# A change to a kernel

A Trainium2 kernel in Tile. Each change is traced through the code before it is run; then its result is given, and at the end why.

## The inputs

From the reference program:

~~~python
D_MODEL = 1024
BATCH = 1
SEQ = 2048
DEPTH = 1
MIX_WIDTH = D_MODEL
CONV_WIDTH = MIX_WIDTH // 2
SGU_WIDTH = MIX_WIDTH - CONV_WIDTH
HEAD_DIM = 64
CONV_HEADS = CONV_WIDTH // HEAD_DIM
SGU_HEADS = SGU_WIDTH // HEAD_DIM
CONV_K = 3
CHUNK = 128
IN_COLS = 3 * CONV_WIDTH + 2 * SGU_WIDTH
D_FF = ((8 * D_MODEL // 3 + 255) // 256) * 256
N_MOD = 6
EPS = 1e-6
kernel_name = "hybrid_shortconv_chunked_sgu_adaln"
_first_inputs = setup_inputs
_narrow_inputs = setup_inputs
_drawn_inputs = setup_inputs
def setup_inputs(seed: int = 0) -> dict:
    key = jax.random.key(seed)
    ks = jax.random.split(key, 20)
    f32 = jnp.float32
    nrm = lambda k, shape, scale: jax.random.normal(k, shape, f32) * scale
    gain = lambda k, shape: 1.0 + 0.02 * jax.random.normal(k, shape, f32)
    return {
        "x": nrm(ks[0], (BATCH, SEQ, D_MODEL), 1.0),
        "c": nrm(ks[1], (BATCH, D_MODEL), 1.0),
        "w_mod": nrm(ks[2], (DEPTH, D_MODEL, N_MOD * D_MODEL), D_MODEL ** -0.5),
        "b_mod": nrm(ks[3], (DEPTH, N_MOD * D_MODEL), 0.01),
        "norm_mix": gain(ks[4], (DEPTH, D_MODEL)),
        "w_in": nrm(ks[5], (DEPTH, D_MODEL, IN_COLS), D_MODEL ** -0.5),
        "conv_w": nrm(ks[6], (DEPTH, CONV_K, CONV_WIDTH), CONV_K ** -0.5),
        "v_norm": gain(ks[7], (DEPTH, SGU_WIDTH)),
        "w_s": nrm(ks[8], (DEPTH, SGU_HEADS, CHUNK, CHUNK), CHUNK ** -0.5),
        "b_s": gain(ks[9], (DEPTH, SGU_HEADS, CHUNK)),
        "out_norm_a": gain(ks[10], (DEPTH, CONV_WIDTH)),
        "out_norm_b": gain(ks[11], (DEPTH, SGU_WIDTH)),
        "w_out": nrm(ks[12], (DEPTH, MIX_WIDTH, D_MODEL), MIX_WIDTH ** -0.5),
        "norm_ffn": gain(ks[13], (DEPTH, D_MODEL)),
        "w_up": nrm(ks[14], (DEPTH, D_MODEL, 2 * D_FF), D_MODEL ** -0.5),
        "w_down": nrm(ks[15], (DEPTH, D_FF, D_MODEL), D_FF ** -0.5),
        "norm_final": gain(ks[16], (D_MODEL,)),
    }
def setup_inputs(seed=0):
    import zlib
    import numpy as np
    out = dict(_first_inputs(seed))
    spreads = {}
    factors = {'b_mod': 3.433,
     'norm_mix': 3.884,
     'v_norm': 8.0,
     'b_s': 8.0,
     'out_norm_a': 7.032,
     'out_norm_b': 7.067,
     'norm_ffn': 4.388,
     'norm_final': 2.906}
    for name, (base, spread) in spreads.items():
        noise = np.random.default_rng([zlib.crc32(name.encode()), seed]).standard_normal(out[name].shape)
        drawn = base * np.exp(spread * noise) if base else spread * noise
        out[name] = __import__('jax').numpy.asarray(drawn.astype(out[name].dtype))
    for name, factor in factors.items():
        out[name] = (out[name] * factor).astype(out[name].dtype)
    return out
def setup_inputs(seed=0):
    out = dict(_narrow_inputs(seed))
    wider = {'v_norm': 6.12, 'b_s': 4.27, 'out_norm_a': 3.33, 'out_norm_b': 3.36, 'norm_final': 3.24}
    for name, times in wider.items():
        mean = out[name].mean()
        out[name] = (mean + times * (out[name] - mean)).astype(out[name].dtype)
    return out
def setup_inputs(seed=0):
    import zlib
    import numpy as np
    out = dict(_drawn_inputs(seed))
    spreads = {}
    factors = {}
    for name, (base, spread) in spreads.items():
        noise = np.random.default_rng([zlib.crc32(name.encode()), seed]).standard_normal(out[name].shape)
        drawn = base * np.exp(spread * noise) if base else spread * noise
        out[name] = __import__('jax').numpy.asarray(drawn.astype(out[name].dtype))
    for name, factor in factors.items():
        out[name] = (out[name] * factor).astype(out[name].dtype)
    return out
~~~

## The kernel

This version passes the check below.

~~~python
from contextlib import ExitStack, nullcontext
import concourse.bass as bass
import concourse.tile as tile
from concourse import mybir
from concourse.masks import make_identity
from concourse._compat import with_exitstack
F32 = mybir.dt.float32
F32R = mybir.dt.float32r
AF = mybir.ActivationFunctionType
ALU = mybir.AluOpType
P = 128
S = 2048
D = 1024
CW = 512
FF = 2816
HD = 64
NH = 8
Q = 512
NQ = S // Q
NB = 2
QB = NQ // NB
KT = D // P
CT = CW // P
NJ = FF // P
NPR = NJ // 2
EPS = 1e-6
HS = 0.375 ** 0.2
V_NMIX, V_NFFN, V_NFIN, V_ONA, V_ONB, V_CW, V_BMOD, V_BS = 0, 8, 16, 24, 28, 32, 44, 92
NVEC = 100
U_CONV, U_V, U_U, U_OUT, U_FF = 0, 12, 16, 20, 28
NU = U_FF + 3 * NJ
LEFT = {"P1": "A11", "P2": "A12", "P3": "S4", "P4": "A22", "P5": "S1", "P6": "S2", "P7": "S3"}
RIGHT = {"P1": "B11", "P2": "B21", "P3": "B22", "P4": "T4", "P5": "T1", "P6": "T2", "P7": "T3"}
RIGHTS = tuple(RIGHT.values())
@with_exitstack
def trunk_kernel(
    ctx: ExitStack,
    tc: tile.TileContext,
    xT: bass.AP,
    crow: bass.AP,
    wpair: bass.AP,
    wmodT: bass.AP,
    vecs: bass.AP,
    vnorm: bass.AP,
    wsT: bass.AP,
    wts: bass.AP,
    outT: bass.AP,
):
    nc = tc.nc
    const = ctx.enter_context(tc.tile_pool(name="const", bufs=1))
    pool = ctx.enter_context(tc.tile_pool(name="pool", bufs=1))
    psum = ctx.enter_context(tc.tile_pool(name="psum", bufs=8, space=bass.MemoryType.PSUM))
    gd = [{n: tc.dram_tile([P, NB, Q], F32, name=f"gd_{p}_{n}") for n in RIGHTS} for p in range(NPR)]
    sd = [tc.dram_tile([P, 4, 512], F32, name=f"sd_{p}") for p in range(NPR)]
    hd = [{n: tc.dram_tile([P, 4, Q], F32, name=f"hd_{b}_{n}") for n in RIGHTS} for b in range(NB)]
    xd = [[tc.dram_tile([P, 4, Q], F32, name=f"xd_{b}_{k}") for k in range(4)] for b in range(NB)]
    rd = [[tc.dram_tile([P, Q], F32, name=f"rd_{b}_{i}") for i in range(QB)] for b in range(NB)]
    def ps_tile(name):
        return psum.tile([P, Q], F32, tag="ps", name=name)
    def panel(name, shape, dt=F32R):
        return pool.tile(shape, dt, tag="panel", name=name, bufs=14)
    def xslot(name, shape, dt=F32):
        return pool.tile(shape, dt, tag="x", name=name, bufs=4)
    def wslot(name):
        return pool.tile([P, 2, 512], F32R, tag="w", name=name, bufs=6)
    def rawslot(name):
        return pool.tile([P, 1024], F32, tag="raw", name=name, bufs=4)
    def tmx(name):
        return pool.tile([P, Q + 2], F32, tag="t", name=name, bufs=17)
    def tmp(name):
        return tmx(name)[:, :Q]
    vec = const.tile([P, NVEC], F32, name="vec")
    ident = const.tile([P, P], F32, name="ident")
    ones_r = {n: const.tile([P, P], F32R, name=f"ones_{n}") for n in (D, CW)}
    for n, ones in ones_r.items():
        nc.vector.memset(ident, 1.0 / n)
        nc.vector.tensor_copy(ones, ident)
    ones_d = ones_r[D].bitcast(F32)
    eps_t = const.tile([P, 1], F32, name="eps_t")
    nc.vector.memset(eps_t, EPS * HS ** -2)
    make_identity(nc, ident)
    mod = const.tile([P, 48], F32, name="mod")
    gain = const.tile([P, 2, KT], F32, name="gain")
    halo = const.tile([P, CT, 2], F32, name="halo")
    nc.vector.memset(halo, 0.0)
    vn_b = const.tile([P, CW], F32, name="vn_b")
    def vcol(i):
        return vec[:, i:i + 1]
    def gcol(dt):
        return mod[:, 40 + dt:41 + dt]
    def rsqrt_into(r, ms, n):
        nc.scalar.activation(r, ms, AF.Abs_reciprocal_sqrt, bias=eps_t, scale=HS ** -2)
        y = tmp("y")[:, :n]
        a = tmp("a")[:, :n]
        nc.vector.tensor_mul(y, r, r)
        nc.vector.scalar_tensor_tensor(out=y, in0=ms, scalar=EPS, in1=y, op0=ALU.add, op1=ALU.mult)
        nc.vector.scalar_tensor_tensor(
            out=a, in0=y, scalar=-10.0 / 3.0 * HS ** 2, in1=y, op0=ALU.add, op1=ALU.mult
        )
        nc.vector.scalar_tensor_tensor(out=r, in0=a, scalar=5.0 * HS ** 4, in1=r, op0=ALU.add, op1=ALU.mult)
    def square_into(acc, src, first, add=None):
        if first:
            square = nc.scalar.activation(acc, src, AF.Square)
        else:
            sq = tmp("sq")[:, :src.shape[-1]]
            square = nc.scalar.activation(sq, src, AF.Square)
            (add or nc.vector).tensor_add(acc, acc, sq)
        return square.ins
    def rms_finish(ms, n, name):
        r = tmp(f"R_{name}")[:, :n]
        rsqrt_into(r, ms, n)
        return r
    def rms_sum(sums, name, add=None):
        total = sums[0]
        for t in sums[1:]:
            (add or nc.gpsimd).tensor_add(total, total, t)
        hi, lo = [pool.tile([P, Q + 2], F32R, tag="t", name=f"{k}_{name}", bufs=17)[:, :Q] for k in ("hi", "lo")]
        nc.scalar.copy(hi, total)
        nc.vector.tensor_sub(lo, total, hi.bitcast(F32))
        return hi, lo
    def rms_rows(halves, n, name):
        ms = ps_tile(f"ms_{name}")
        for k, h in enumerate(halves):
            nc.tensor.matmul(ms, ones_r[n], h, start=k == 0, stop=k == 1)
        return rms_finish(ms, Q, name)
    def split(dst, src, sub=None):
        nc.scalar.copy(dst[:, 0, :], src)
        (sub or nc.vector).tensor_sub(dst[:, 1, :], src, dst[:, 0, :].bitcast(F32))
    last = {}
    def load_raw(u, name):
        raw = rawslot(f"raw_{name}")
        last["load"] = nc.sync.dma_start(raw, wts[u]).ins
        return raw
    def halves(u, name, slot=None):
        raw = load_raw(u, name)
        out = []
        for k in range(2):
            w = (slot or wslot)(f"w_{name}_{k}")
            split(w, raw[:, k * 512:k * 512 + 512])
            out.append(w)
        return out
    def mm3(ps, l_hi, l_lo, r_hi, r_lo, start, stop, onto=False):
        nc.tensor.matmul(ps, l_hi, r_hi, start=start, stop=False, skip_group_check=onto)
        nc.tensor.matmul(ps, l_hi, r_lo, start=False, stop=False, skip_group_check=onto)
        nc.tensor.matmul(ps, l_lo, r_hi, start=False, stop=stop, skip_group_check=onto)
    def project(ps, ws, hq, kts=range(KT)):
        for kt in kts:
            w = ws[kt // 4]
            ksl = slice(kt % 4 * P, kt % 4 * P + P)
            mm3(ps, w[:, 0, ksl], w[:, 1, ksl], hq[kt][:, 0, :], hq[kt][:, 1, :], kt == 0, kt == KT - 1)
    cw = xslot("cw", [P, 2, D])
    cb = cw[:, 0, :]
    def add_bias(t):
        nc.vector.tensor_add(mod[:, t:t + 1], mod[:, t:t + 1], vcol(V_BMOD + t))
    def modulation(t, w):
        nc.vector.scalar_tensor_tensor(
            out=w, in0=w, scalar=1.0, in1=cb, op0=ALU.mult, op1=ALU.mult, accum_out=mod[:, t:t + 1]
        )
        add_bias(t)
    def gains(i, g0, kt):
        nc.vector.scalar_tensor_tensor(
            out=gain[:, i, kt:kt + 1], in0=mod[:, 24 * i + 8 + kt:24 * i + 9 + kt], scalar=1.0,
            in1=vcol(g0 + kt), op0=ALU.add, op1=ALU.mult,
        )
    todo = list(range(16, 48))
    def more_modulation(n):
        for _ in range(min(n, len(todo))):
            t = todo.pop(0)
            raw = rawslot(f"wm_{t}")
            nc.sync.dma_start(raw, wmodT[t - 16])
            modulation(t, raw)
            if 32 <= t < 40:
                gains(1, V_NFFN, t - 32)
    def scaled(dst, src, r, i, kt):
        nc.vector.scalar_tensor_tensor(
            out=dst, in0=src, scalar=gain[:, i, kt:kt + 1], in1=r, op0=ALU.mult, op1=ALU.mult
        )
    def shifted(h, u, i, kt):
        sh = mod[:, 24 * i + kt:24 * i + kt + 1]
        nc.scalar.activation(h[:, 0, :], u, AF.Identity, bias=sh)
        nc.vector.scalar_tensor_tensor(
            out=h[:, 1, :], in0=u, scalar=sh, in1=h[:, 0, :].bitcast(F32), op0=ALU.add, op1=ALU.subtract
        )
    def load_x(q):
        xs = []
        for kt in range(KT):
            xt = tmx(f"xin_{q}_{kt}")[:, :Q]
            nc.sync.dma_start(xt, xT[q, :, kt, :])
            xs.append(xt)
        return xs
    def x_squares(q, xs, add=None):
        acc = tmp(f"acc_sx_{q}")
        for kt in range(KT):
            square_into(acc, xs[kt], kt == 0, add)
        return acc
    def hi_lo_views(name, n):
        out = []
        for k in range(n // 2):
            t = panel(f"{name}_{k}", [P, 2, 2, Q])
            out += [t[:, 0], t[:, 1]]
        return out
    class Inputs:
        def __init__(self, q):
            self.q, self.h, self.t = q, [], None
        def add(self, src, r, kt, busy=False):
            if kt % 2 == 0:
                self.t = panel(f"h_{self.q}_{kt}", [P, 2, 2, Q])
            h = self.t[:, kt % 2]
            if busy:
                nc.gpsimd.tensor_mul(src, src, r)
                nc.scalar.activation(src, src, AF.Identity, bias=mod[:, kt:kt + 1], scale=gain[:, 0, kt:kt + 1])
                split(h, src)
            else:
                u = tmp(f"u_{self.q}_{kt}")
                scaled(u, src, r, 0, kt)
                shifted(h, u, 0, kt)
            self.h.append(h)
            return h
    class Conv:
        def __init__(self, b):
            self.b = b
            self.ya = None
            self.begun = set()
        def gate(self, ct, i, cg, hc, bg):
            b = self.b
            if self.ya is None:
                self.ya = [xslot(f"ya_{b}_{k}", [P, 4, Q]) for k in range(QB)]
                self.acc = [tmp(f"acc_sa_{b}_{k}") for k in range(QB)]
            cgs = tmp(f"cg_{b}_{ct}_{i}")
            nc.scalar.copy(cgs, cg)
            z = tmx(f"z_{b}_{ct}_{i}")
            nc.vector.tensor_copy(z[:, 0:2], halo[:, ct, :])
            nc.vector.tensor_mul(z[:, 2:], hc, cgs)
            nc.vector.tensor_copy(halo[:, ct, :], z[:, Q:Q + 2])
            t = tmp(f"cv_{b}_{ct}_{i}")
            nc.scalar.mul(t, z[:, 0:Q], vcol(V_CW + ct))
            for k in (1, 2):
                nc.vector.scalar_tensor_tensor(
                    out=t, in0=z[:, k:k + Q], scalar=vcol(V_CW + 4 * k + ct), in1=t,
                    op0=ALU.mult, op1=ALU.add,
                )
            y = self.ya[i][:, ct, :]
            nc.vector.tensor_mul(y, bg, t)
            square_into(self.acc[i], y, i not in self.begun)
            self.begun.add(i)
        def total(self):
            self.sums = [rms_sum([acc], f"a{self.b}_{i}") for i, acc in enumerate(self.acc)]
        def normalise(self, i):
            r = rms_rows(self.sums[i], CW, f"a{self.b}_{i}")
            for ct in range(CT):
                nc.vector.tensor_mul(self.ya[i][:, ct, :], self.ya[i][:, ct, :], r)
        def split(self, i):
            views = hi_lo_views(f"ya_{self.b}_{i}", CT)
            for ct in range(CT):
                scaled_split(views[ct], self.ya[i][:, ct, :], vcol(V_ONA + ct))
            return views
    def scaled_split(h, src, col):
        nc.scalar.mul(h[:, 0, :], src, col)
        nc.vector.scalar_tensor_tensor(
            out=h[:, 1, :], in0=src, scalar=col, in1=h[:, 0, :].bitcast(F32), op0=ALU.mult, op1=ALU.subtract
        )
    def token_rms(t, name):
        n = Q // P
        ms = pool.tile([P, n], F32, tag="ms", name=f"ms_{name}", bufs=1)
        for c in range(n):
            sq = tmp(f"sq_{name}")
            nc.scalar.activation(sq, t[:, c, :], AF.Square, accum_out=ms[:, c:c + 1])
        nc.vector.tensor_scalar_mul(ms, ms, 1.0 / CW)
        r = pool.tile([P, n], F32, tag="rt", name=f"rt_{name}", bufs=2)
        rsqrt_into(r, ms, n)
        return r
    def token_major(u0, hqs, outs, name, after=lambda kt: None):
        pss = [[ps_tile(f"{name}_{i}_{c}") for c in range(Q // P)] for i in range(len(hqs))]
        for kt in range(KT):
            if kt % 2 == 0:
                ws = halves(u0 + kt // 2, f"{name}_{kt // 2}")
            w = ws[kt % 2]
            for i, hq in enumerate(hqs):
                for c in range(Q // P):
                    csl = slice(c * P, c * P + P)
                    mm3(pss[i][c], hq[kt][:, 0, csl], hq[kt][:, 1, csl], w[:, 0, :], w[:, 1, :],
                        kt == 0, kt == KT - 1)
            after(kt)
        for i, out in enumerate(outs):
            for c in range(Q // P):
                nc.scalar.activation(out[:, c, :], pss[i][c], AF.Gelu_apprx_tanh)
    def spatial_gate(u, vn, ws_sb, name):
        for hp in range(NH // 2):
            ps = ps_tile(f"mx_{name}_{hp}").rearrange("p (h c d) -> p h c d", h=2, d=HD)
            for k in range(2):
                h = 2 * hp + k
                dsl = slice(h * HD, h * HD + HD)
                nc.tensor.matmul(ps[:, k], ws_sb[:, h * P:h * P + P], vn[:, :, dsl], start=True, stop=True)
            for k in range(2):
                h = 2 * hp + k
                dsl = slice(h * HD, h * HD + HD)
                nc.vector.scalar_tensor_tensor(
                    out=u[:, :, dsl], in0=ps[:, k], scalar=vcol(V_BS + h), in1=u[:, :, dsl],
                    op0=ALU.add, op1=ALU.mult,
                )
        r = token_rms(u, f"y_{name}")
        for c in range(Q // P):
            nc.vector.tensor_scalar_mul(u[:, c, :], u[:, c, :], r[:, c:c + 1])
    def channel_major(y, name):
        out = hi_lo_views(f"yb_{name}", CT)
        for ct in range(CT):
            ps = ps_tile(f"tr_{name}_{ct}")
            for c in range(Q // P):
                csl = slice(c * P, c * P + P)
                nc.tensor.transpose(ps[:, csl], y[:, c, ct * P:ct * P + P], ident)
            scaled_split(out[ct], ps, vcol(V_ONB + ct))
        return out
    def spatial_weights(dst):
        nc.sync.dma_start(dst.rearrange("p (h i) -> p h i", h=NH), wsT)
        nc.gpsimd.affine_select(
            out=dst.rearrange("p (h i) -> p h i", h=NH), in_=dst.rearrange("p (h i) -> p h i", h=NH),
            compare_op=ALU.is_ge, fill=0.0, base=0, pattern=[[0, NH], [1, P]], channel_multiplier=-1,
        )
    def mixer(b, hT, conv, ws_sb, step):
        vn = [panel(f"v_{b}_{i}", [P, 4, Q], F32) for i in range(QB)]
        conv.total()
        token_major(U_V, hT, vn, f"v{b}", lambda kt: (more_modulation(2), step()))
        for i in range(QB):
            conv.normalise(i)
        for i, v in enumerate(vn):
            r = token_rms(v, f"v{b}_{i}")
            for c in range(Q // P):
                nc.vector.scalar_tensor_tensor(
                    out=v[:, c, :], in0=v[:, c, :], scalar=r[:, c:c + 1], in1=vn_b, op0=ALU.mult, op1=ALU.mult
                )
        us = [panel(f"u_{b}_{i}", [P, 4, Q], F32) for i in range(QB)]
        y = []
        token_major(U_U, hT[:1], us[:1], f"u{b}_0", lambda kt: (more_modulation(1), step()))
        spatial_gate(us[0], vn[0], ws_sb, f"{b}_0")
        y.append(conv.split(0))
        def after(kt):
            step()
            if kt == 5:
                y[0] += channel_major(us[0], f"{b}_0")
        token_major(U_U, hT[1:], us[1:], f"u{b}_1", after)
        spatial_gate(us[1], vn[1], ws_sb, f"{b}_1")
        y.append(conv.split(1))
        return y, lambda: channel_major(us[1], f"{b}_1")
    def out_proj(b, y, late, step):
        xt = [xslot(f"x1_{b}_{k}", [P, 2, 2, Q]) for k in range(4)]
        for k in range(4):
            for d in range(2):
                nc.sync.dma_start(xt[k][:, d], xT[QB * b:QB * b + QB, :, 2 * k + d, :].rearrange("q p c -> p q c"))
        x1 = [xt[dt // 2][:, dt % 2] for dt in range(KT)]
        for i in range(QB):
            acc = tmp(f"s1_{b}_{i}")
            for dt in range(KT):
                ws = halves(U_OUT + dt, f"o{b}_{i}_{dt}")
                ps = ps_tile(f"o{b}_{i}_{dt}")
                project(ps, ws, y[i])
                x = x1[dt][:, i]
                nc.vector.scalar_tensor_tensor(
                    out=x, in0=ps, scalar=mod[:, 16 + dt:17 + dt], in1=x, op0=ALU.mult, op1=ALU.add
                )
                nc.sync.dma_start(xd[b][dt // 2][:, 2 * (dt % 2) + i, :], x)
                if dt < KT - 1:
                    square_into(acc, x, dt == 0)
                else:
                    sq = tmp("sq")
                    nc.scalar.activation(sq, x, AF.Square)
                if (i, dt) == (0, 1):
                    y[1] += late()
                step()
            late_rms.append((b, i, rms_sum([acc, sq], f"1{b}_{i}")))
    late_rms = []
    def finish_rms():
        for b, i, sums in late_rms:
            r = rms_rows(sums, D, f"1{b}_{i}")
            nc.sync.dma_start(rd[b][i], r)
        late_rms.clear()
    class Late:
        def __init__(self):
            self.stores = []
        def put(self, dst, t):
            self.stores.append((dst, t))
        def flush(self):
            with tc.issue_after(last["load"]):
                for dst, t in self.stores:
                    nc.sync.dma_start(dst, t)
            self.stores = []
    def ffn_inputs(b):
        late = Late()
        def put(name, kt, t):
            late.put(hd[b][name][:, kt, :], t)
        def get(i, kt):
            t = tmp(f"b_{b}_{i}_{kt}")
            nc.sync.dma_start(t, xd[b][kt // 2][:, 2 * (kt % 2) + i, :])
            return t
        def scale(i, t):
            nc.gpsimd.tensor_mul(t, t, rs[i])
        def shift(kt, t):
            nc.scalar.activation(
                t, t, AF.Identity, bias=mod[:, 24 + kt:25 + kt], scale=gain[:, 1, kt:kt + 1]
            )
        rs = [tmp(f"r_{b}_{i}") for i in range(QB)]
        for i in range(QB):
            nc.sync.dma_start(rs[i], rd[b][i])
        yield
        for kt in range(4):
            late.flush()
            b11, t1 = get(0, kt), get(1, kt)
            yield
            scale(0, b11)
            scale(1, t1)
            yield
            shift(kt, b11)
            shift(kt, t1)
            put("B11", kt, b11)
            t2 = get(1, kt + 4)
            yield
            late.flush()
            nc.gpsimd.tensor_sub(t1, t1, b11)
            put("T1", kt, t1)
            scale(1, t2)
            yield
            late.flush()
            shift(kt + 4, t2)
            put("B22", kt, t2)
            b21 = get(0, kt + 4)
            yield
            late.flush()
            scale(0, b21)
            yield
            shift(kt + 4, b21)
            put("B21", kt, b21)
            nc.gpsimd.tensor_sub(t2, t2, t1)
            put("T2", kt, t2)
            yield
            late.flush()
            nc.gpsimd.tensor_sub(b11, t2, b11)
            put("T3", kt, b11)
            yield
            late.flush()
            nc.gpsimd.tensor_sub(b21, b21, t2)
            put("T4", kt, b21)
            yield
        late.flush()
    def down_sums():
        late = Late()
        def get(p, name):
            t = tmp(f"{name}_d{p}")
            u = U_FF + 3 * (2 * p + int(name[2]) - 1) + 2
            nc.sync.dma_start(t, wts[u][:, 512 * (int(name[1]) - 1):][:, :512])
            return t
        def put(p, name, t):
            late.put(sd[p][:, ("S2", "S1", "S4", "S3").index(name), :], t)
        for p in range(NPR):
            a21, a22, a11 = [get(p, n) for n in ("A21", "A22", "A11")]
            nc.gpsimd.tensor_add(a21, a21, a22)
            put(p, "S1", a21)
            nc.gpsimd.tensor_sub(a11, a21, a11)
            put(p, "S2", a11)
            yield
            late.flush()
            nc.gpsimd.tensor_sub(a22, a22, a11)
            put(p, "S3", a22)
            a12 = get(p, "A12")
            nc.gpsimd.tensor_sub(a12, a12, a11)
            put(p, "S4", a12)
            yield
            late.flush()
    ORDER_UP = ("P1", "P5", "P6", "P2", "P7", "P3", "P4")
    BACKGROUND_0, BACKGROUND_1 = (1, 2, 4, 5), (2, 5)
    ORDER_DOWN = ("P1", "P6", "P7", "P4", "P5", "P3", "P2")
    class Panel:
        def __init__(self, b):
            self.b, self.t = b, {}
        def load(self, name):
            self.raw = []
            for kt in range(4):
                raw = tmp(f"raw_{name}_{self.b}_{kt}")
                nc.sync.dma_start(raw, hd[self.b][name][:, kt, :])
                self.raw.append(raw)
        def split(self, name):
            self.t[name] = hi_lo_views(f"{name}_{self.b}", 4)
            for kt in range(4):
                split(self.t[name][kt], self.raw[kt])
        def steps(self):
            for p in ORDER_UP:
                self.load(RIGHT[p])
                yield
                self.split(RIGHT[p])
                yield
    class Up:
        def __init__(self, b, j, t):
            self.b, self.j, self.t = b, j, t
            self.w, self.ps = {}, {}
            self.rg, self.ru = [load_raw(U_FF + 3 * j + k, f"gu{b}_{j}_{k}") for k in range(2)]
            self.sx = {}
        def put(self, name, src):
            if name[0] == "A":
                self.w[name] = wslot(f"{name}_{self.b}_{self.j}")
            else:
                k = "S1S2S3S4".index(name) // 4
                if k not in self.sx:
                    self.sx[k] = xslot(f"ws_{self.b}_{self.j}_{k}", [P, 2, 2, 512], F32R)
                self.w[name] = self.sx[k][:, int(name[1]) % 2]
            split(self.w[name], src)
        def weights(self, p):
            a11, a12, a21, a22 = self.rg[:, :512], self.rg[:, 512:], self.ru[:, :512], self.ru[:, 512:]
            if p == "P1":
                self.put("A11", a11)
                nc.gpsimd.tensor_add(a21, a21, a22)
                nc.gpsimd.tensor_sub(a11, a21, a11)
            elif p == "P5":
                self.put("S1", a21)
                nc.gpsimd.tensor_sub(a21, a22, a11)
            elif p == "P6":
                self.put("S2", a11)
            elif p == "P2":
                self.put("A12", a12)
                nc.gpsimd.tensor_sub(a12, a12, a11)
            elif p == "P7":
                self.put("S3", a21)
            elif p == "P3":
                self.put("S4", a12)
            else:
                self.put("A22", a22)
        def product(self, p):
            n = f"{self.b}_{self.j}"
            bank = {"P5": "d", "P3": "d", "P2": "e"}.get(p, "a")
            first = p in ("P1", "P5", "P2")
            if first:
                self.ps[bank] = ps_tile(f"gu{n}_{bank}")
            ps = self.ps[bank]
            w, t = self.w[LEFT[p]], self.t[RIGHT[p]]
            for kt in range(4):
                ksl = slice(kt * P, kt * P + P)
                mm3(ps, w[:, 0, ksl], w[:, 1, ksl], t[kt][:, 0, :], t[kt][:, 1, :],
                    first and kt == 0, kt == 3, not first)
            return getattr(self, "after_" + p)()
        def copy(self, name, bank):
            t = tmp(f"{name}_{self.b}_{self.j}")
            return t, nc.scalar.copy(t, self.ps[bank]).ins
        def after_P1(self):
            self.s, ins = self.copy("s", "a")
            return ins
        def after_P5(self):
            self.c22, ins = self.copy("c22", "d")
            return ins
        def after_P6(self):
            self.u, ins = self.copy("u", "a")
            return ins
        def after_P2(self):
            nc.vector.tensor_add(self.s, self.ps["e"], self.s)
            return nc.scalar.activation(self.s, self.s, AF.Silu).ins
        def after_P7(self):
            return nc.vector.tensor_add(self.c22, self.ps["a"], self.c22).ins
        def after_P3(self):
            nc.vector.tensor_add(self.u, self.ps["d"], self.u)
            nc.scalar.activation(self.u, self.u, AF.Silu)
            return nc.vector.tensor_mul(self.c22, self.c22, self.u).ins
        def after_P4(self):
            return nc.vector.tensor_mul(self.s, self.ps["a"], self.s).ins
    class Pair:
        def __init__(self, b, p, t):
            self.b, self.p = b, p
            self.us = [Up(b, 2 * p + k, t) for k in range(2)]
        def weights(self, prod):
            for u in self.us:
                u.weights(prod)
        def product(self, prod):
            for u in self.us:
                ins = u.product(prod)
            return ins
        def put(self, name, g):
            nc.sync.dma_start(gd[self.p][name][:, self.b, :], g)
        def sums(self):
            (b11, t1), (b21, b22) = [(u.s, u.c22) for u in self.us]
            nc.gpsimd.tensor_sub(t1, t1, b11)
            self.t2 = tmp(f"t2_{self.b}_{self.p}")
            nc.gpsimd.tensor_sub(self.t2, b22, t1)
        def stores(self):
            (b11, t1), (b21, b22) = [(u.s, u.c22) for u in self.us]
            for name, g in (("B11", b11), ("B21", b21), ("B22", b22), ("T1", t1), ("T2", self.t2)):
                self.put(name, g)
            nc.gpsimd.tensor_sub(b11, self.t2, b11)
            nc.gpsimd.tensor_sub(b21, b21, self.t2)
        def last_stores(self):
            self.put("T3", self.us[0].s)
            self.put("T4", self.us[1].s)
    def ups(panels, begin, backgrounds):
        todo = [(b, p) for b in range(NB) for p in range(NPR)]
        pair, before = begin, None
        for n, (b, p) in enumerate(todo):
            after = Pair(*todo[n + 1], panels[todo[n + 1][0]].t) if n + 1 < len(todo) else None
            bg = backgrounds[b]
            due = pair.due
            for k, prod in enumerate(ORDER_UP):
                ins = pair.product(prod)
                with tc.issue_after(ins):
                    if k == 0 and due:
                        pair.weights(due)
                    if k and after:
                        after.weights(ORDER_UP[k - 1])
                if p == NPR - 1 and b + 1 < NB:
                    if k:
                        panels[b + 1].split(RIGHT[ORDER_UP[k - 1]])
                    panels[b + 1].load(RIGHT[prod])
                elif p == 0 and b and k == 0:
                    panels[b].split(RIGHT[ORDER_UP[-1]])
                if before:
                    if k == 0:
                        before.sums()
                    if k == 3:
                        with tc.issue_after(last["load"]):
                            before.stores()
                    if k == 5:
                        with tc.issue_after(last["load"]):
                            before.last_stores()
                if k in (BACKGROUND_0, BACKGROUND_1)[b]:
                    next(bg, None)
            if after:
                after.due = ORDER_UP[-1]
            if p == NPR - 1:
                for _ in bg:
                    pass
            before, pair = pair, after
        return before
    def down(last_pair):
        x, ps = [[] for _ in range(NB)], {}
        fs = [Finish(b, x[b]) for b in range(NB)]
        def left(prod, p):
            w = wslot(f"{LEFT[prod]}_d{p}")
            name = LEFT[prod]
            if name[0] == "A":
                src = wts[U_FF + 3 * (2 * p + int(name[2]) - 1) + 2][:, 512 * (int(name[1]) - 1):][:, :512]
            else:
                src = sd[p][:, ("S2", "S1", "S4", "S3").index(name), :]
            raw = tmp(f"raw_{name}_d{p}")
            last["load"] = nc.sync.dma_start(raw, src).ins
            split(w, raw)
            return w
        def right(prod, p):
            t = panel(f"{RIGHT[prod]}_d{p}", [P, 2, NB * Q])
            raw = rawslot(f"raw_{RIGHT[prod]}_d{p}")
            nc.sync.dma_start(raw, gd[p][RIGHT[prod]].rearrange("p b q -> p (b q)"))
            split(t, raw)
            return [t[:, :, b * Q:b * Q + Q] for b in range(NB)]
        def products(prod, p, b, w, t, first, ss=range(4)):
            for s in ss:
                ssl = slice(s * P, s * P + P)
                mm3(ps[b, s], w[:, 0, ssl], w[:, 1, ssl], t[:, 0, :], t[:, 1, :],
                    first and p == 0, p == NPR - 1, not first)
        def update(b, s, hi, i):
            dt = s + 4 * hi
            nc.vector.scalar_tensor_tensor(
                out=x[b][dt][:, i], in0=ps[b, s], scalar=gcol(dt), in1=x[b][dt][:, i], op0=ALU.mult, op1=ALU.add
            )
        lands = {"P1": (0, 0), "P6": (0, 1), "P7": (1, 1), "P4": (1, 0), "P5": (1, 1), "P3": (0, 1)}
        early = {("P1", p): (left("P1", p), right("P1", p)) for p in range(3)}
        last_pair.sums()
        last_pair.stores()
        last_pair.last_stores()
        for prod in ORDER_DOWN[:-1]:
            first = prod in ("P1", "P5")
            if first:
                for b in range(NB):
                    for s in range(4):
                        ps[b, s] = ps_tile(f"d_{prod}_{b}_{s}")
            for p in range(NPR):
                w, t = early.pop((prod, p), None) or (left(prod, p), right(prod, p))
                for b in range(NB):
                    products(prod, p, b, w, t[b], first)
                if prod == "P1" and 2 <= p < 10:
                    b, k = (p - 2) % 2, (p - 2) // 2
                    xt = (panel if b else xslot)(f"x2_{b}_{k}", [P, 2, 2, Q], F32)
                    with tc.issue_after(last["load"]):
                        nc.sync.dma_start(xt.rearrange("p a q c -> p (a q) c"), xd[b][k])
                    x[b] += [xt[:, 0], xt[:, 1]]
                if p in (3, 7) and prod in ("P5", "P3"):
                    fs[p // 4].squares(int(prod == "P3"), range(4, KT))
            for b in range(NB):
                for s in range(4):
                    update(b, s, *lands[prod])
        lag = 6
        rights, lefts = {}, {}
        for n in range(NPR + lag):
            while len(rights) < min(n + 3, NPR):
                rights[len(rights)] = right("P2", len(rights))
            for b in range(NB):
                p = n - b * lag
                for k in range(5 if n == NPR + 1 else 3):
                    if 0 <= p + k < NPR and (b, p + k) not in lefts:
                        lefts[b, p + k] = left("P2", p + k)
                if p == 0:
                    for s in range(4):
                        ps[b, s] = ps_tile(f"d_P2_{b}_{s}")
                if 0 <= p < NPR - 3 * b:
                    products("P2", p, b, lefts[b, p], rights[p][b], True)
            if n == 0:
                for f in fs:
                    f.squares(1, range(4))
                    f.add_up(1)
            if n in (2, 4):
                fs[n // 2 - 1].normalise(1)
            if n == NPR - 1:
                for s in range(4):
                    update(0, s, 0, 0)
                    fs[0].square(0, s)
                fs[0].add_up(0, nc.vector)
            if n == NPR + 1:
                fs[0].normalise(0, spare=True)
        for s in range(4):
            for p in range(NPR - 3, NPR):
                products("P2", p, 1, lefts[1, p], rights[p][1], True, [s])
            update(1, s, 0, 0)
            fs[1].square(0, s)
            if s < 3:
                nc.vector.tensor_add(fs[1].sums[0][0], fs[1].sums[0][0], fs[1].sums[0][s + 1])
        ms = ps_tile("ms_last")
        nc.tensor.matmul(ms, ones_d, fs[1].sums[0][0], start=True, stop=False)
        nc.tensor.matmul(ms, ones_d, fs[1].sums[0][4], start=False, stop=True)
        fs[1].normalise(0, rms_finish(ms, Q, "last"))
    class Finish:
        def __init__(self, b, x):
            self.b, self.x, self.sums, self.total = b, x, {}, {}
        def add_up(self, i, add=None):
            self.total[i] = rms_sum(self.sums[i], f"f{self.b}_{i}", add)
        def square(self, i, dt):
            sq = tmp("sq")
            nc.scalar.activation(sq, self.x[dt][:, i], AF.Square)
            self.sums.setdefault(i, []).append(sq)
        def squares(self, i, dts=range(KT)):
            acc = tmp(f"sf_{self.b}_{i}")
            for dt in dts:
                square_into(acc, self.x[dt][:, i], dt == dts[0], nc.gpsimd)
            self.sums.setdefault(i, []).append(acc)
        def normalise(self, i, r=None, spare=False):
            if r is None:
                r = rms_rows(self.total[i], D, f"f{self.b}_{i}")
            for dt in range(KT):
                xi = self.x[dt][:, i]
                if spare:
                    nc.scalar.mul(xi, xi, vcol(V_NFIN + dt))
                    nc.gpsimd.tensor_mul(xi, xi, r)
                else:
                    nc.vector.scalar_tensor_tensor(
                        out=xi, in0=xi, scalar=vcol(V_NFIN + dt), in1=r, op0=ALU.mult, op1=ALU.mult
                    )
                nc.sync.dma_start(outT[QB * self.b + i, :, dt, :], xi)
    def start():
        n = 8
        nc.scalar.activation(mod[:, 0:1], eps_t, AF.Silu)
        c_sb = rawslot("c_sb")[:1, :]
        nc.sync.dma_start(c_sb, crow)
        xs = load_x(0)
        nc.sync.dma_start(vec, vecs)
        cps = [ps_tile(f"c_{k}") for k in range(2)]
        for k in range(2):
            nc.tensor.matmul(cps[k], ones_d[:1, :], c_sb[:, k * Q:k * Q + Q], start=True, stop=True)
        ms = ps_tile("ms_x0")
        conv = Conv(0)
        pss = [ps_tile(f"c0_{u}_0") for u in range(n)]
        acc = tmp("sx_0")
        for kt in range(KT):
            square = square_into(acc, xs[kt], kt == 0)
            if kt in (3, 5):
                k = (kt - 3) // 2
                with tc.issue_after(square):
                    nc.scalar.activation(cb[:, k * Q:k * Q + Q], cps[k], AF.Silu, scale=float(D))
        nc.tensor.matmul(ms, ones_d, acc, start=True, stop=True)
        h0 = Inputs(0)
        for kt in range(KT):
            pair = xslot(f"wp_{kt}", [P, 2, D])
            nc.sync.dma_start(pair, wpair[kt])
            raw = rawslot(f"raw_c0_k{kt}")
            nc.sync.dma_start(
                raw.rearrange("p (u c) -> p u c", u=n),
                wts[U_CONV:U_CONV + n, :, kt * P:kt * P + P].rearrange("u p c -> p u c"),
            )
            if kt == 0:
                nc.gpsimd.tensor_mul(pair[:, 0, :], pair[:, 0, :], cb)
                nc.scalar.activation(pair[:, 0, :], pair[:, 0, :], AF.Copy, accum_out=mod[:, 0:1])
            else:
                with tc.issue_after(head) if kt == 1 else nullcontext():
                    modulation(kt, pair[:, 0, :])
            with tc.issue_after(head) if kt == 1 else nullcontext():
                modulation(8 + kt, pair[:, 1, :])
            gains(0, V_NMIX, kt)
            w = panel(f"c0_k{kt}", [P, 2, 1024])
            split(w, raw, nc.gpsimd)
            if kt == 0:
                r = rms_finish(ms, Q, "x0")
                with tc.issue_after(nc.cur_bb.bb.instructions[-1]):
                    add_bias(0)
            h = h0.add(xs[kt], r, kt)
            head = nc.cur_bb.bb.instructions[-1]
            for u in range(n):
                sl = slice(u * P, u * P + P)
                mm3(pss[u], w[:, 0, sl], w[:, 1, sl], h[:, 0, :], h[:, 1, :], kt == 0, kt == KT - 1)
        xs = []
        for k in range(2):
            half = panel(f"x_1_{k}", [P, 4, Q], F32)
            nc.sync.dma_start(half, xT[1, :, 4 * k:4 * k + 4, :])
            xs += [half[:, t, :] for t in range(4)]
        total = rms_sum([x_squares(1, xs)], "x1")
        row = {(u, 0): ps for u, ps in enumerate(pss)}
        def unit(u, i, h, ws=None):
            ws = ws or halves(U_CONV + u, f"c0_{u}_{i}")
            row[u, i] = ps_tile(f"c0_{u}_{i}")
            project(row[u, i], ws, h)
        def gate(ct, i):
            conv.gate(ct, i, *[row[3 * ct + k, i] for k in range(3)])
        gate(0, 0)
        gate(1, 0)
        unit(8, 0, h0.h)
        r = rms_rows(total, D, "x1")
        h1 = Inputs(1)
        for kt in range(KT):
            h1.add(xs[kt], r, kt)
        gate(2, 0)
        spatial_weights(cw[:, 1, :])
        nc.sync.dma_start(vn_b, vnorm.partition_broadcast(P))
        for u in (9, 10, 11):
            unit(u, 0, h0.h)
        gate(3, 0)
        for u in (9, 10, 11, 8, 6, 7, 0, 1, 2, 3, 4, 5):
            unit(u, 1, h1.h)
            more_modulation(1)
            if u in (11, 7, 2, 5):
                gate(u // 3, 1)
        return [h0.h, h1.h], conv, cw[:, 1, :]
    def prepare(b, hT):
        for i in range(QB):
            q = QB * b + i
            with tc.issue_after(last["load"]):
                xs = load_x(q)
            yield
            h = Inputs(q)
            hT.append(h.h)
            acc = tmp(f"sx_{q}")
            for kt in range(KT):
                square_into(acc, xs[kt], kt == 0, nc.gpsimd)
                yield
            total = rms_sum([acc], f"x{q}")
            for _ in range(4):
                yield
            r = rms_rows(total, D, f"x{q}")
            for kt in range(KT):
                h.add(xs[kt], r, kt, True)
                yield
    def restart(b, hT, step):
        conv = Conv(b)
        ws_sb = xslot(f"ws_{b}", [P, D])
        spatial_weights(ws_sb)
        for ct in range(CT):
            ws = [halves(U_CONV + 3 * ct + k, f"c{b}_{ct}_{k}") for k in range(3)]
            for i in range(QB):
                row = []
                for k in range(3):
                    ps = ps_tile(f"c{b}_{3 * ct + k}_{i}")
                    project(ps, ws[k], hT[i])
                    row.append(ps)
                conv.gate(ct, i, *row)
                step()
            if ct == 0:
                finish_rms()
        return hT, conv, ws_sb
    def stepper(g, n=1):
        return lambda: [next(g, None) for _ in range(n)]
    hT, conv, ws_sb = start()
    h0, hT = hT, []
    def later():
        for _ in range(14):
            yield
        yield from prepare(1, hT)
    g = later()
    y, late = mixer(0, h0, conv, ws_sb, stepper(g))
    out_proj(0, y, late, stepper(g, 2))
    for _ in g:
        pass
    g = ffn_inputs(0)
    step = stepper(g)
    restart_step = lambda: None if late_rms else step()
    hT, conv, ws_sb = restart(1, hT, restart_step)
    y, late = mixer(1, hT, conv, ws_sb, stepper(g, 2))
    for _ in g:
        pass
    panels = [Panel(b) for b in range(NB)]
    def begin():
        yield from panels[0].steps()
    g = begin()
    out_proj(1, y, late, stepper(g))
    for _ in g:
        pass
    first = Pair(0, 0, panels[0].t)
    for prod in ORDER_UP:
        first.weights(prod)
    first.due = None
    def inputs():
        finish_rms()
        yield from ffn_inputs(1)
    down(ups(panels, first, [inputs(), down_sums()]))
def _columns(a):
    return a.reshape(-1, P).T
def _k_tiles(w):
    return w.reshape(-1, P, w.shape[1]).transpose(1, 0, 2)
def _layouts(x, c, w_mod, b_mod, norm_mix, w_in, conv_w, v_norm, w_s, b_s,
             out_norm_a, out_norm_b, w_out, norm_ffn, w_up, w_down, norm_final):
    import numpy as np
    units = []
    for ct in range(CT):
        for k in (1, 2, 0):
            o = k * CW + ct * P
            units.append(_k_tiles(w_in[0][:, o:o + P]))
    for o in (2048, 1536):
        for k in range(4):
            units.append(_k_tiles(w_in[0][2 * k * P:(2 * k + 2) * P, o:o + CW]))
    for dt in range(KT):
        units.append(_k_tiles(w_out[0][:, dt * P:dt * P + P]))
    for j in range(NJ):
        units.append(_k_tiles(w_up[0][:, j * P:j * P + P]))
        units.append(_k_tiles(w_up[0][:, FF + j * P:FF + j * P + P]))
        units.append(w_down[0][j * P:j * P + P])
    pairs = w_mod[0].T.reshape(6, KT, P, D)[:2].transpose(1, 2, 0, 3)
    vecs = np.concatenate(
        [_columns(norm_mix[0]), _columns(norm_ffn[0]), _columns(norm_final), _columns(out_norm_a[0]),
         _columns(out_norm_b[0]), _columns(conv_w[0].reshape(-1)), _columns(b_mod[0]), b_s[0].T], axis=1)
    return {
        "xT": x[0].T.reshape(KT, P, NQ, Q).transpose(2, 1, 0, 3),
        "crow": c[0],
        "wpair": pairs,
        "wmodT": w_mod[0].T.reshape(48, P, D)[16:],
        "vecs": vecs,
        "vnorm": v_norm[0],
        "wsT": w_s[0].transpose(2, 0, 1),
        "wts": np.stack([u.reshape(P, 1024) for u in units]),
    }
def kernel(**inputs):
    import numpy as np
    import concourse.bacc as bacc
    from concourse.bass_utils import run_bass_kernel_spmd
    nc = bacc.Bacc("TRN2", target_bir_lowering=False, num_devices=1, dynamic_dma_scratch_size=1024)
    arrays, args = {}, []
    for name, a in _layouts(**{k: np.asarray(v) for k, v in inputs.items()}).items():
        a = np.ascontiguousarray(a)
        arrays[f"in_{name}"] = a
        args.append(nc.dram_tensor(f"in_{name}", a.shape, mybir.dt.from_np(a.dtype), kind="ExternalInput").ap())
    out = nc.dram_tensor("outT", (NQ, P, KT, Q), F32, kind="ExternalOutput").ap()
    with tile.TileContext(nc) as tc:
        trunk_kernel(tc, *args, out)
    r = run_bass_kernel_spmd(nc, [arrays], core_ids=[0])
    got = r.results[0]["outT"]
    return np.ascontiguousarray(got.transpose(0, 3, 2, 1)).reshape(1, S, D)
~~~

## The check

Each version is built for the chip and then run in the instruction-level simulator with its race detector on. The run must end, and the outputs must be finite and agree with the reference within bounds. A version can fail by a data race, a semaphore race, a deadlock, NaN or inf, wrong values, a read of memory that it has not written, or a refusal by the build. The simulator fills memory that was never written with NaN and refuses most reads of bytes that still belong to an earlier tile. Tile gives a tile its slot at its first write; tiles of one tag take their slots in the order in which the code first writes them, while other ready work may be reordered; a deadlock over slots is found when the kernel is built.

## Change 1, to the kernel above

~~~diff
--- before.py
+++ after.py
@@ -693,12 +693,12 @@
                         ps[b, s] = ps_tile(f"d_P2_{b}_{s}")
                 if 0 <= p < NPR - 3 * b:
                     products("P2", p, b, lefts[b, p], rights[p][b], True)
-            if n == 0:
-                for f in fs:
-                    f.squares(1, range(4))
-                    f.add_up(1)
-            if n in (2, 4):
-                fs[n // 2 - 1].normalise(1)
+            if n in (1, 2):
+                fs[n - 1].squares(1, range(4), (nc.gpsimd, nc.vector)[n - 1])
+            if n in (2, 3):
+                fs[n - 2].add_up(1, (nc.gpsimd, nc.vector)[n - 2])
+            if n in (4, 5):
+                fs[n - 4].normalise(1)
             if n == NPR - 1:
                 for s in range(4):
                     update(0, s, 0, 0)
@@ -711,11 +711,11 @@
                 products("P2", p, 1, lefts[1, p], rights[p][1], True, [s])
             update(1, s, 0, 0)
             fs[1].square(0, s)
-            if s < 3:
-                nc.vector.tensor_add(fs[1].sums[0][0], fs[1].sums[0][0], fs[1].sums[0][s + 1])
+            if s in (1, 2):
+                nc.vector.tensor_add(fs[1].sums[0][0], fs[1].sums[0][0], fs[1].sums[0][s])
         ms = ps_tile("ms_last")
-        nc.tensor.matmul(ms, ones_d, fs[1].sums[0][0], start=True, stop=False)
-        nc.tensor.matmul(ms, ones_d, fs[1].sums[0][4], start=False, stop=True)
+        for k in (0, 3, 4):
+            nc.tensor.matmul(ms, ones_d, fs[1].sums[0][k], start=k == 0, stop=k == 4)
         fs[1].normalise(0, rms_finish(ms, Q, "last"))
     class Finish:
         def __init__(self, b, x):
@@ -726,10 +726,10 @@
             sq = tmp("sq")
             nc.scalar.activation(sq, self.x[dt][:, i], AF.Square)
             self.sums.setdefault(i, []).append(sq)
-        def squares(self, i, dts=range(KT)):
+        def squares(self, i, dts=range(KT), add=None):
             acc = tmp(f"sf_{self.b}_{i}")
             for dt in dts:
-                square_into(acc, self.x[dt][:, i], dt == dts[0], nc.gpsimd)
+                square_into(acc, self.x[dt][:, i], dt == dts[0], add or nc.gpsimd)
             self.sums.setdefault(i, []).append(acc)
         def normalise(self, i, r=None, spare=False):
             if r is None:
@@ -778,9 +778,9 @@
                 nc.gpsimd.tensor_mul(pair[:, 0, :], pair[:, 0, :], cb)
                 nc.scalar.activation(pair[:, 0, :], pair[:, 0, :], AF.Copy, accum_out=mod[:, 0:1])
             else:
-                with tc.issue_after(head) if kt == 1 else nullcontext():
+                with tc.issue_after(head):
                     modulation(kt, pair[:, 0, :])
-            with tc.issue_after(head) if kt == 1 else nullcontext():
+            with tc.issue_after(head) if kt else nullcontext():
                 modulation(8 + kt, pair[:, 1, :])
             gains(0, V_NMIX, kt)
             w = panel(f"c0_k{kt}", [P, 2, 1024])
@@ -812,13 +812,16 @@
         unit(8, 0, h0.h)
         r = rms_rows(total, D, "x1")
         h1 = Inputs(1)
-        for kt in range(KT):
-            h1.add(xs[kt], r, kt)
-        gate(2, 0)
-        spatial_weights(cw[:, 1, :])
-        nc.sync.dma_start(vn_b, vnorm.partition_broadcast(P))
-        for u in (9, 10, 11):
-            unit(u, 0, h0.h)
+        for u in (9, 10, 11, None):
+            for _ in range(2):
+                kt = len(h1.h)
+                h1.add(xs[kt], r, kt)
+            if u:
+                unit(u, 0, h0.h)
+            if u == 9:
+                gate(2, 0)
+                spatial_weights(cw[:, 1, :])
+                nc.sync.dma_start(vn_b, vnorm.partition_broadcast(P))
         gate(3, 0)
         for u in (9, 10, 11, 8, 6, 7, 0, 1, 2, 3, 4, 5):
             unit(u, 1, h1.h)
@@ -894,6 +897,8 @@
         first.weights(prod)
     first.due = None
     def inputs():
+        for _ in range(2):
+            yield
         finish_rms()
         yield from ffn_inputs(1)
     down(ups(panels, first, [inputs(), down_sums()]))
~~~

### Trace

**1. The diff, hunk by hunk.**
- `down`, P2 loop: the i=1 squares, sums and normalise move from n=0, 2, 4 to n=1..5. One half's adds move from GpSimd to VectorE. Tags `t` and `ps`.
- `down`, tail: the running add lags one trip, and three matmuls go into `ms_last` instead of two.
- `Finish.squares`: new argument `add`.
- `start`: `tc.issue_after(head)` applies for every kt ≥ 1. `mod`, VectorE.
- `start`: `h1.add` is spread between units 9, 10 and 11; `gate(2, 0)`, `spatial_weights` and the `vn_b` load come after unit 9.
- `inputs()`: two empty yields before `finish_rms()`. Tags `t`, `ps`; DRAM `rd[1]`, `hd[1]`.

**2. P2 loop: is every square summed before use?** `lands` gives (0,1) to P6 and P3 and (1,1) to P7 and P5, so all of `x[b][dt][:, 1]` is updated before the P2 loop. `sums[1]` already holds the dt 4..7 accumulator from the P3 pass. At n=1 `fs[0].squares(1, range(4), gpsimd)` appends the second entry. At n=2 the `squares` line runs for `fs[1]` with VectorE, then `fs[0].add_up(1, gpsimd)` finds two entries. At n=3 `fs[1].add_up(1, vector)` also finds two. At n=4 and 5 `normalise(1)` reads `total[1]`, set at 2 and 3. All operands are SBUF fp32, so GpSimd is legal.

**3. P2 loop: slots.** Do the later tiles overfill `ps`? From n=0 the b=0 group holds 4 banks; `ms` at n=4 and n=5 makes 6. At n=6 `ps[1, s]` asks for 4, so it may wait for two `ms` banks. Those are read only by `rsqrt_into` on ScalarE and VectorE, which need no product from n=6 on. They therefore free themselves. On tag `t`, four partial sums, two new accumulators, one pair of `hi`/`lo`, a square and a few left raws stay well under 17. The `R`, `y`, `a` tiles come after the sums are gone.

**4. Tail sum.** Does the shifted index lose a square? Before the tail, `fs[1].sums[0]` is [acc]. After s=0 it is [acc, sq0]. At s=1 the list is [acc, sq0, sq1], and index 1 adds sq0. At s=2 index 2 adds sq1. After s=3 indices 3 and 4 are sq2 and sq3. The matmuls over k=0, 3, 4 thus total acc+sq0+sq1, sq2 and sq3: all five terms, once each. `start` is true only at k=0 and `stop` only at 4, one bank, one group. On accumulation, the Trainium skill's PSUM page has the first matmul clear the bits and later ones add, which is the form here.

**5. `issue_after(head)`.** `head` is taken right after `h0.add(xs[kt], r, kt)`, whose last instruction with `busy` false is the VectorE op in `shifted`. At kt=1 the value is kt=0's; at kt=7 it is kt=6's. At kt=0 the else branch is skipped and `if kt else nullcontext()` never evaluates `head`, so no unset name is read. Can the edge close a cycle? `head(kt-1)` needs the shift column `mod[:, kt-1]`, `gains(kt-1)`, `r`, `xs`, a `t` slot and an `h` panel. None depends on `modulation(kt)`. Panels: 8 for `c0_k*` plus 4 for `h_0` is 12 of 14 even with no release. Pair slots of tag `x` free after modulation of earlier kt, also before it. The edges point backwards only.

**6. Interleaved `h1.add`.** `kt = len(h1.h)` runs 0,1 | 2,3 | 4,5 | 6,7 over u = 9, 10, 11, None; `add` appends each time, so eight views exist before `unit(u, 1, h1.h)`. The even kt creates the panel, the odd one uses its second half. `if u:` skips None. `gate(2, 0)` reads rows 6, 7, 8, all made earlier; with `ms`, unit 9 and those three, 5 banks are live. `gate(3, 0)` comes after unit 11. Halo order holds: `gate(2, 0)` still precedes `gate(2, 1)`. `r` lives on through one gate: a few `t` tiles more, nowhere near 17. `cw[:, 1, :]` and `vn_b` are still written before `mixer`, their first reader, and `cb` is the other half of `cw`.

**7. `inputs()`: is `hd[1]` complete before it is loaded?** `ffn_inputs` has 1 + 4·9 = 37 yields. Next #1 and #2 are empty; #3 runs `finish_rms` and the `rs` loads; #4..#39 are the 36 steps; #40 does the final `late.flush()`. `BACKGROUND_0` gives 4 calls per pair, so pairs 0..9 make exactly 40. Pair 10, k=0, runs `panels[1].load("B11")` before any further call. Every store is in program order ahead of every load, with nothing to spare, and Tile tracks the DRAM tiles.

**8. `inputs()`: banks and `t` slots.** `finish_rms` now sits at pair 0, k=4. Banks a, d, e for two `Up`s are 6, plus two `ms`: 8, and e is already consumed by `after_P2`. Tag `t`: four `hi`/`lo` plus s, c22, u twice is 10; `R`, `y`, `a` twice is 16 even before the first ones free.

In steady state, does the phase shift exceed 17? Each kt takes 9 steps over 4 slots, so the old start slots were k=2, 4, 5, 1; the new are 5, 1, 2, 4: the same four phases. The heaviest is a `get` for b21 at k=2: 4 + 1 from `before`, 6 from the pair, 2 `rs`, 4 of b11, t1, t2, b21 = 17. It fits exactly, and is the load already reached at pair 1 before the change.

One succession is new: kt=1 ending at call #21 (pair 5, k=1) and kt=2 starting at #22 (k=2). There 6 + 5 + 2 + b21 + t2 is 15, and two new tiles make 17. An old b11 store still in flight would only delay the second, since that DMA follows a past weight load and needs no later `t` tile.

**9. Weighing.** No step reached a fault. The riskiest access is the load of `hd[1]` in pair 10, closed by `if k in (BACKGROUND_0, BACKGROUND_1)[b]`, which supplies exactly 40 calls in time. Second is the 17-slot peak on tag `t`, unchanged in size. The version is expected to pass, with slot deadlock the remaining danger.

Verdict before the run: it passes the check (chance of passing: 88 in 100).

### Result

The version passed the check.

## Why change 1 passed

A near version deadlocked:

~~~text
DeadlockException: Deadlock detected!
Tile ms_f0_1_14377 (needed by I-14378, InstMatmult from kernel.py::124) is waiting for a slot of tag 'ps' of pool 'psum' (bufs=8); all of that tag's slots are held by d_P2_0_0_14181, d_P2_0_1_14182, d_P2_0_2_14183, d_P2_0_3_14184, d_P2_1_0_14361, d_P2_1_1_14362, d_P2_1_2_14363, d_P2_1_3_14364.
If the tiles on a line above must be live at the same time, raise bufs= for their tag or give some of them another tag.
  line 948, in kernel: with tile.TileContext(nc) as tc:
~~~

From that version to this one (the hunks that bear on the fault; 5 others are left out):

~~~diff
--- before.py
+++ after.py
@@ -694,10 +694,10 @@
                 if 0 <= p < NPR - 3 * b:
                     products("P2", p, b, lefts[b, p], rights[p][b], True)
-            if n in (2, 4):
-                fs[n // 2 - 1].squares(1, range(4))
-            if n in (3, 5):
-                fs[n // 2 - 1].add_up(1)
-            if n in (6, 8):
-                fs[n // 2 - 3].normalise(1)
+            if n in (1, 2):
+                fs[n - 1].squares(1, range(4), (nc.gpsimd, nc.vector)[n - 1])
+            if n in (2, 3):
+                fs[n - 2].add_up(1, (nc.gpsimd, nc.vector)[n - 2])
+            if n in (4, 5):
+                fs[n - 4].normalise(1)
             if n == NPR - 1:
                 for s in range(4):
~~~

The place most likely to break is tag `ps` in the P2 loop. It has 8 slots. The four `d_P2_0_*` banks are claimed at n=0 and released only after `update(0, s, 0, 0)` at n=10 (`NPR - 1`); since `lag = 6`, the four `d_P2_1_*` banks are claimed at n=6.

The line that keeps it right is `if n in (4, 5): fs[n - 4].normalise(1)`. Both `ms` banks are asked for while only `d_P2_0_*` is held, so at most 6 are in use. Their readers in `rsqrt_into` need no later product, so they free by themselves, and the second group at most waits for them.

The near version had `if n in (6, 8): fs[n // 2 - 3].normalise(1)`. At n=6 the `d_P2_1_*` tiles come first in the code, and the message lists exactly those eight banks as holding every slot while `ms_f0_1_14377` waits. `d_P2_0_*` cannot finish: later products need left `raw` tiles of tag `t`, which are first written after `R_f0_1`, which needs that `ms`. This tag-`t` link is read from the code and is likely; the message names only `ps`.

The deciding rule, first writes of one tag in code order, is the check's statement about Tile. The build failed, so nothing reached a chip.

The trace in hindsight. The forecast was right. Step 3 decided it: 4 banks plus two `ms` make 6, and `ps[1, s]` then waits only for banks that free themselves. Two of its tag-`t` words are false. "one pair of `hi`/`lo`": two pairs are live together, the first written at n=2 and read at n=4, the second written at n=3 and read at n=5. "come after the sums are gone": the two i=0 partial sums stay, one until n=10, one until the tail. Neither reaches 17. Step 8's exact 17-slot peak and step 7's 40 calls recount correctly, and the pass settles both for the build and the simulator. Step 9 put the `hd[1]` load first in risk; the near version's run points to `ps`.

To carry over. When a reduction that needs its own PSUM tile is moved inside a loop holding long-lived accumulators, count the tag's slots at the new trip, including groups claimed earlier in that same trip. Then check that every tile it waits on can be released without work that depends on the reduction.
